# A change to a kernel

A Trainium2 kernel in raw Bass. Each change is traced through the code before it is run; then its result is given, and at the end why.

## The inputs

From the reference program:

~~~python
D_MODEL = 1024
BATCH = 1
SEQ = 256
DEPTH = 2
HEAD_DIM = 64
CHUNK = 64
Q_BLOCK = 128
N_HEADS_A = 8
N_HEADS_B = 8
N_HEADS_C = 8
N_HEADS_D = 8
N_KV_D = 2
LEFT_CHUNKS_C = 8
REL_CLIP = 128
WINDOW_D = 128
WINDOW_CHUNKS_D = WINDOW_D // CHUNK
D_FF = 2816
D_PLE = 256
EPS = 1e-6
NEG = -1e30
A_W = N_HEADS_A * HEAD_DIM
B_W = N_HEADS_B * HEAD_DIM
C_W = N_HEADS_C * HEAD_DIM
D_W = N_HEADS_D * HEAD_DIM
KV_W = N_KV_D * HEAD_DIM
MIX_EVEN = A_W + B_W
MIX_ODD = C_W + D_W
IN_EVEN = 3 * A_W + N_HEADS_A + 3 * B_W
IN_ODD = 3 * C_W + D_W + 2 * KV_W
kernel_name = 'hybrid_streaming_fox_sb_chunk_swa'
_drawn_inputs = setup_inputs
def setup_inputs(seed: int = 0) -> dict:
    key = jax.random.key(seed)
    ks = jax.random.split(key, 24)
    f32 = jnp.float32
    ne = (DEPTH + 1) // 2
    no = DEPTH // 2
    def w(k, shape, fan_in):
        return jax.random.normal(k, shape, f32) * fan_in ** -0.5
    def gain(k, shape):
        return 1.0 + 0.01 * jax.random.normal(k, shape, f32)
    return {
        'x': jax.random.normal(ks[0], (BATCH, SEQ, D_MODEL), f32),
        'p': jax.random.normal(ks[1], (DEPTH, BATCH, SEQ, D_PLE), f32),
        'ln_ffn1': gain(ks[2], (DEPTH, D_MODEL)),
        'w_ffn1_gu': w(ks[3], (DEPTH, D_MODEL, 2 * D_FF), D_MODEL),
        'w_ffn1_down': w(ks[4], (DEPTH, D_FF, D_MODEL), D_FF),
        'ln_mix': gain(ks[5], (DEPTH, D_MODEL)),
        'w_in_even': w(ks[6], (ne, D_MODEL, IN_EVEN), D_MODEL),
        'b_forget': 1.0 + 5.0 * jax.random.uniform(ks[7], (ne, N_HEADS_A), f32),
        'w_out_even': w(ks[8], (ne, MIX_EVEN, D_MODEL), MIX_EVEN),
        'w_in_odd': w(ks[9], (no, D_MODEL, IN_ODD), D_MODEL),
        'rel_bias': 0.1 * jax.random.normal(ks[10], (no, N_HEADS_C, 2 * REL_CLIP + 1), f32),
        'sinks': 0.5 * jax.random.normal(ks[11], (no, N_HEADS_D), f32),
        'w_out_odd': w(ks[12], (no, MIX_ODD, D_MODEL), MIX_ODD),
        'ln_ffn2': gain(ks[13], (DEPTH, D_MODEL)),
        'w_ffn2_gu': w(ks[14], (DEPTH, D_MODEL, 2 * D_FF), D_MODEL),
        'w_ffn2_down': w(ks[15], (DEPTH, D_FF, D_MODEL), D_FF),
        'ln_ple': gain(ks[16], (DEPTH, D_MODEL)),
        'w_ple_gate': w(ks[17], (DEPTH, D_MODEL, D_MODEL), D_MODEL),
        'w_ple_proj': w(ks[18], (DEPTH, D_PLE, D_MODEL), D_PLE),
        'ln_final': gain(ks[19], (D_MODEL,)),
    }
def setup_inputs(seed=0):
    import zlib
    import numpy as np
    out = dict(_drawn_inputs(seed))
    spreads = {}
    factors = {'ln_ffn1': 8.0,
     'ln_mix': 8.0,
     'rel_bias': 31.774,
     'sinks': 7.806,
     'ln_ffn2': 8.0,
     'ln_ple': 64.0,
     'ln_final': 32.215}
    for name, (base, spread) in spreads.items():
        noise = np.random.default_rng([zlib.crc32(name.encode()), seed]).standard_normal(out[name].shape)
        drawn = base * np.exp(spread * noise) if base else spread * noise
        out[name] = __import__('jax').numpy.asarray(drawn.astype(out[name].dtype))
    for name, factor in factors.items():
        out[name] = (out[name] * factor).astype(out[name].dtype)
    return out
~~~

## The kernel

This version passes the check below. Parts that the changes do not touch are left out, as marked.

~~~python
from contextlib import ExitStack
import concourse.bass as bass
from concourse import mybir
ALU = mybir.AluOpType
ACT = mybir.ActivationFunctionType
AX_X = mybir.AxisListType.X
F32 = mybir.dt.float32
F32R = mybir.dt.float32r
BF16 = mybir.dt.bfloat16
I32 = mybir.dt.int32
P = 128
D_MODEL, SEQ, D_FF, D_PLE, DEPTH = 1024, 256, 2816, 256, 2
HD = 64
HEADS = 8
# ... lines 15 to 17 left out
KD = D_MODEL // P
KF = D_FF // P
KPLE = D_PLE // P
TOK = SEQ // P
EPS = 1e-6
BIG = 1e30
RING = 4
CH = KD * 256
CH_DOWN = (KF // 2) * P
LOGITS = 3 * P
MAGIC = 0x5F3759DF
NO_SIGN = 0x7FFFFFFF
SCALE = HD ** -0.5
class Phase:
    def __init__(self, kind, layer, which, c0, chunks, units):
        self.kind, self.layer, self.which, self.c0, self.chunks = kind, layer, which, c0, chunks
        self.unit = units
def plan():
    phases, c = [], 0
    for layer in range(DEPTH):
        for kind, which, chunks, unit in (
            ("gu", 0, 2 * KF // 2, CH // 2), ("down", 0, 2 * KD, CH_DOWN // 2),
            ("in", 0, 12 if layer == 0 else 9, CH // 2), ("out", 0, 4, CH // 2),
            ("gu", 1, 2 * KF // 2, CH // 2), ("down", 1, 2 * KD, CH_DOWN // 2),
            ("proj", 0, 1, CH // 2), ("gate", 0, 4, CH // 2),
        ):
# ... lines 44 to 46 left out
def in_tiles(layer):
    tiles = []
    chunk = 0
    for group in range(2):
        neg = not (layer == 0 and group == 1)
        scale = -SCALE if neg else SCALE
        if layer == 1 and group == 1:
            tiles.append((chunk, 0, "k", 4, 1.0))
            for t in range(TOK):
                tiles.append((chunk, P, "vd", t, 1.0))
            chunk += 1
            for j in range(2):
                for n in range(2):
                    tiles.append((chunk, n * P, "q", 4 + 2 * j + n, scale))
                chunk += 1
            break
        for what in "qkv":
            for j in range(2):
                for n in range(2):
                    if what == "v":
                        tiles.append((chunk, 0, "v", (group, j, n), 1.0))
                    else:
# ... lines 69 to 74 stand in the diff
        if ph.kind == "down":
            ends += [T + r // 2 + 1 for r in range(ph.chunks)]
            T += KD
        elif ph.kind == "in":
            tiles = in_tiles(ph.layer)
# ... lines 80 to 87 stand in the diff
    return ends
def trunk(nc, x, p, ln_ffn1, w_ffn1_gu, w_ffn1_down, ln_mix, w_in_even, b_forget, w_out_even, w_in_odd,
          rel_bias, sinks, w_out_odd, ln_ffn2, w_ffn2_gu, w_ffn2_down, ln_ple, w_ple_gate, w_ple_proj,
          ln_final, out):
    phases, n_chunks = plan()
    n_ffn = 0
    for ph in phases:
        if ph.kind == "gu":
# ... lines 96 to 101 left out
    with ExitStack() as ctx:
        def sb(name, shape, dt):
            return ctx.enter_context(nc.sbuf_tensor(name, shape, dt))
        def sem(name):
            return ctx.enter_context(nc.semaphore(name))
        xT = sb("xT", [P, KD, SEQ], F32)
# ... lines 108 to 110 left out
        with ExitStack() as region:
            osp = region.enter_context(nc.sbuf_tensor("osp", [P, KD, 2, SEQ], F32R))
            qT = region.enter_context(nc.sbuf_tensor("qT", [P, 8, SEQ], F32))
            kT = region.enter_context(nc.sbuf_tensor("kT", [P, 8, SEQ], F32))
            vN = region.enter_context(nc.sbuf_tensor("vN", [P, TOK, 2 * GROUP_W], F32))
            onat = region.enter_context(nc.sbuf_tensor("onat", [P, 2, TOK, P], F32))
        with ExitStack() as region:
            hankel = region.enter_context(nc.sbuf_tensor("hankel", [P, HEADS, 257], F32))
        with ExitStack() as region:
            xin = region.enter_context(nc.sbuf_tensor("xin", [P, TOK, D_MODEL], F32))
            gin = region.enter_context(nc.sbuf_tensor("gin", [P, P], F32))
            proj = region.enter_context(nc.sbuf_tensor("proj", [P, KD, SEQ], F32))
            yT = region.enter_context(nc.sbuf_tensor("yT", [P, KD, SEQ], F32))
            yN = region.enter_context(nc.sbuf_tensor("yN", [P, TOK, D_MODEL], F32))
            rel_sb = region.enter_context(nc.sbuf_tensor("rel_sb", [HEADS, 3 * P], F32))
        hff = sb("hff", [P, KF, 2, SEQ], F32R)
        with ExitStack() as region:
            xsB = region.enter_context(nc.sbuf_tensor("xsB", [P, KD, 2, SEQ], F32R))
        with ExitStack() as region:
            pin = region.enter_context(nc.sbuf_tensor("pin", [P, TOK, D_PLE], F32))
            psp = region.enter_context(nc.sbuf_tensor("psp", [P, KPLE, 2, SEQ], F32R))
        bias = sb("bias", [P, HEADS, LOGITS], F32)
        probs = sb("probs", [P, 2, LOGITS], F32)
        probsT = sb("probsT", [P, 2, LOGITS], F32)
        bias_swa = sb("bias_swa", [P, 2, LOGITS], F32)
        mask_causal = sb("mask_causal", [P, LOGITS], F32)
# ... lines 137 to 146 left out
        silu = sb("silu", [P, SEQ], F32)
        hidden = sb("hidden", [P, SEQ], F32)
        tile_b = sb("tile_b", [P, 2, SEQ], F32)
        tile_s = sb("tile_s", [P, SEQ], F32)
        sq = sb("sq", [P, 2, SEQ], F32)
        sqsum = sb("sqsum", [P, SEQ], F32)
        rstd = sb("rstd", [P, SEQ], F32)
        rdiag = sb("rdiag", [P, TOK, P], F32)
        var = sb("var", [P, 2], F32)
        nhalf = sb("nhalf", [P, 2], F32)
        rcol = sb("rcol", [P, 2], F32)
        rtmp = sb("rtmp", [P, 2], F32)
# ... lines 159 to 170 left out
        ps = ctx.enter_context(nc.psum_tensor("ps", [P, 8, 512], F32))
        BANK_OT, BANK_S, BANK_PT, BANK_O = 3, 4, 6, 7
        BANK_COL, BANK_ROW = 7, 6
# ... lines 174 to 176 left out
        tile_done = sem("tile_done")
        in_x, in_g, in_p, in_small = sem("in_x"), sem("in_g"), sem("in_p"), sem("in_small")
        in_rel, rel_out, rel_back, rel_ext = sem("in_rel"), sem("rel_out"), sem("rel_back"), sem("rel_ext")
        consts = sem("consts")
        dist_abs, dist_done = sem("dist_abs"), sem("dist_done")
        gains_t, gains_ready = sem("gains_t"), sem("gains_ready")
        gu_b, gu_sum, gu_norm = sem("gu_b"), sem("gu_sum"), sem("gu_norm")
        gu_silu, gu_prod, gu_hi, gu_lo = sem("gu_silu"), sem("gu_prod"), sem("gu_hi"), sem("gu_lo")
        tb_ready, ts_ready = sem("tb_ready"), sem("ts_ready")
        resid, xs_hi, xs_lo = sem("resid"), sem("xs_hi"), sem("xs_lo")
        sq_ready, sq_added = sem("sq_ready"), sem("sq_added")
        col_done, row_done = sem("col_done"), sem("row_done")
        nstep, rcol_ready, rdiag_ready, rstd_ready = sem("nstep"), sem("rcol_ready"), sem("rdiag_ready"), sem("rstd_ready")
        qkv_ready = sem("qkv_ready")
        wf_hi, wf_lo, fl_done, f_step, f_act = sem("wf_hi"), sem("wf_lo"), sem("fl_done"), sem("f_step"), sem("f_act")
        fcum_done, fk_done, bias_ready = sem("fcum_done"), sem("fk_done"), sem("bias_ready")
        f_biased = sem("f_biased")
        chunk_bias = sem("chunk_bias")
        swa_bias = sem("swa_bias")
        k_swapped = sem("k_swapped")
        scores_done, logits_ready = sem("scores_done"), sem("logits_ready")
        exp_done, pt_done, pt_ready = sem("exp_done"), sem("pt_done"), sem("pt_ready")
        sb_abs, sb_e, sb_log, sb_sp, incl_done, sb_a = sem("sb_abs"), sem("sb_e"), sem("sb_log"), sem("sb_sp"), sem("incl_done"), sem("sb_a")
        pv_done, o_step, o_ready = sem("pv_done"), sem("o_step"), sem("o_ready")
# ... lines 201 to 207 stand in the diff
            return 4 * (f // 2 % 2) + f % 2
        def gain(norm, m):
            col = (norm % 4) * DEPTH * KD + (norm // 4) * KD + m if norm < 4 * DEPTH else 4 * DEPTH * KD + m
            return gains[:, col:col + 1]
        def stream(norm):
            return xsB if norm == 4 else xsA
# ... lines 214 to 217 left out
        def head_q(g):
            _, group, h = heads[g]
            r = HD * (h % 2)
            return slice(r, r + HD), 4 * group + h // 2
# ... lines 222 to 226 left out
        def head_v(g):
            layer, group, h = heads[g]
# ... lines 229 to 234 stand in the diff
            at = [n for n, (_, _, what, idx, _) in enumerate(IN_TILES[layer]) if want(what, idx)]
            return len(IN_TILES[0]) * layer + max(at) + 1
        def weight_source(ph, r):
            i = ph.layer
            if ph.kind == "gu":
# ... lines 240 to 242 left out
            if ph.kind == "down":
                w = (w_ffn1_down, w_ffn2_down)[ph.which]
                m, half = r
# ... lines 246 to 260 left out
        def _(sp):
            def load(ph, r, c, lap=0):
# ... lines 263 to 265 left out
                dst = raw[:, c % RING, 0:k * n].rearrange("p (k n) -> p k n", k=k)
                sp.dma_start(dst, weight_source(ph, r)).then_inc(landed[c % RING], 16)
            x_rows = x[0].rearrange("(t p) d -> p t d", p=P)
            for t in range(TOK):
                sp.dma_start(xin[:, t, :], x_rows[:, t, :]).then_inc(in_x, 16)
            for n, g in enumerate((ln_ffn1, ln_mix, ln_ffn2, ln_ple)):
                rows = DEPTH * KD
                sp.dma_start(gin[n * rows:(n + 1) * rows, :], g.rearrange("l (k p) -> (l k) p", p=P)).then_inc(in_g, 16)
            sp.dma_start(gin[4 * DEPTH * KD:(4 * DEPTH + 1) * KD, :], ln_final.rearrange("(k p) -> k p", p=P)).then_inc(in_g, 16)
            for ph in phases:
                c0 = ph.c0
                if ph.kind == "gu":
                    for r in range(RING):
                        load(ph, (r // 2, r % 2), c0 + r)
                    with sp.Fori(0, (ph.chunks - RING - 2) // RING) as i:
                        for r in range(RING):
                            load(ph, (2 * i + (r + RING) // 2, r % 2), c0 + RING + r, lap=i)
                    for r in range(ph.chunks - 2, ph.chunks):
                        load(ph, (r // 2, r % 2), c0 + r)
                elif ph.kind == "down":
                    with sp.Fori(0, ph.chunks // RING) as i:
                        for r in range(RING):
                            load(ph, (2 * i + r // 2, r % 2), c0 + r, lap=i)
                else:
# ... lines 290 to 299 stand in the diff
            def const(ins):
                made[0] += 1
# ... lines 302 to 366 left out
        def _(act):
# ... lines 368 to 379 left out
            def advance(to):
                while ptr[0] < min(to, 2 * n_chunks):
                    split_unit(ptr[0], phase_of(ptr[0]))
                    ptr[0] += 1
# ... lines 384 to 394 left out
            def gate_up(ph):
                T0, F0, c0 = state["T"], ph.F0, ph.c0
# ... lines 397 to 417 left out
                state["bank"] = 0
            def second_half(bank, n=SEQ):
                T, E = state["T"], state["E"]
                act.wait_ge(tile_done, T + 1)
                if E >= 2:
                    act.wait_ge(ts_ready, E - 1)
                act.activation(tile_b[:, E % 2, 0:n], ps[:, bank, n:2 * n], ACT.Copy).then_inc(tb_ready, 1)
                state["T"] += 1
                state["E"] += 1
# ... lines 427 to 450 stand in the diff
            act.dma_start(rel_scratch.ap(), rel_sb[:]).then_inc(rel_out, 16)
            advance(2 * RING)
            def down(ph, norm):
# ... lines 454 to 460 stand in the diff
                    src = bass.AP(rel_scratch, 0, [[1, P], [3 * P, HEADS], [1, 257]])
# ... lines 462 to 468 stand in the diff
                    else:
                        advance(2 * (c + RING))
                    last = chunk
                    if ph.layer == 1 and what == "k" and idx == 4:
# ... lines 473 to 475 left out
                    if ph.layer == 0 and n == 0:
                        nc.scalar.preload_act_table_set("natural_log_exp_and_others")
                        act.wait_ge(f_step, 4)
                        act.activation(fa[:], fa[:], ACT.Exp, scale=-1.0).then_inc(f_act, 1)
                        act.wait_ge(f_act, 1)
                        act.activation(fa[:], fa[:], ACT.Ln, bias=1.0).then_inc(f_act, 1)
            def attention(layer):
                first = 2 * HEADS * layer
                n = 2 * HEADS
                for i in range(n + 3):
                    g = first + i
                    if i < n:
                        s, b = g % 2, soft_no[g]
                        if not is_sb[g]:
                            for t in range(TOK):
                                act.wait_ge(logits_ready, 2 * b + t + 1)
                                sl = slice(0, P) if t == 0 else slice(P, LOGITS)
                                act.activation(probs[:, s, sl], probs[:, s, sl], ACT.Exp, bias=negmax[:, s, t:t + 1],
                                               scale=-1.0, accum_out=rowsum[:, g % 4, t:t + 1]).then_inc(exp_done, 1)
# ... lines 495 to 499 left out
                        else:
                            k = stick_no[g]
                            act.wait_ge(sb_abs, k + 1)
                            act.activation(probs[:, s], probs[:, s], ACT.Exp, scale=-1.0).then_inc(sb_e, 1)
# ... lines 504 to 511 left out
                    if 3 <= i and (g - 3) % 2 == 1:
                        pair = (g - 3) // 2
                        act.wait_ge(ot_done, pair + 1)
                        act.activation(osp[:, pair % KD, 0, :], ps[:, BANK_OT, 0:SEQ], ACT.Copy).then_inc(os_hi, 1)
            def mixer_out(ph, norm):
                act.wait_ge(o_ready, 2 * HEADS * (ph.layer + 1))
                act.dma_start(pin[:], p[ph.layer, 0].rearrange("(t p) d -> p t d", p=P)).then_inc(in_p, 16)
                for m in range(KD):
                    second_half(m % 4)
                    advance(2 * (ph.c0 + m // 2 + RING) + m % 2)
# ... lines 522 to 538 stand in the diff
                    gate_up(ph)
                elif ph.kind == "down":
                    down(ph, norm)
                    norm += 1
                elif ph.kind == "in":
                    mixer_in(ph)
                    attention(ph.layer)
                elif ph.kind == "out":
# ... lines 547 to 554 stand in the diff
            def split_unit(u, ph, lap=0):
                c, half = u // 2, u % 2
                s, n = c % RING, ph.unit
                sl = slice(half * n, (half + 1) * n)
                dve.wait_ge(hi, u + 1 + 2 * RING * lap)
                dve.tensor_tensor(wsp[:, s, 1, sl], raw[:, s, sl], wsp[:, s, 0, sl].bitcast(F32), ALU.subtract).then_inc(lo, 1)
            def phase_of(u):
                return [ph for ph in phases if ph.c0 <= u // 2][-1]
            def advance(to):
                while ptr[0] < min(to, 2 * n_chunks):
                    split_unit(ptr[0], phase_of(ptr[0]))
                    ptr[0] += 1
            state = {"T": 0, "E": 0, "n": 0, "o": 0}
            def hidden_step(F, b, f, units):
                dve.wait_ge(gu_b, F + 1)
                dve.tensor_tensor(gate_n[:], ps[:, b:b + 3:2, 0:SEQ], tile_b[:], ALU.add).then_inc(gu_sum, 1)
                dve.wait_ge(gu_sum, F + GU_START + 1)
                dve.tensor_tensor(gate_n[:], gate_n[:], rstd[:].unsqueeze(1).broadcast_to([P, 2, SEQ]), ALU.mult).then_inc(gu_norm, 1)
# ... lines 573 to 601 left out
            def add_halves(bank, dst=None, n=SEQ):
                T, E = state["T"], state["E"]
                dve.wait_ge(tb_ready, E + 1)
                if dst is None and n_qkv[0]:
                    dve.wait_ge(qkv_ready, n_qkv[0])
                dve.tensor_tensor(tile_s[:, 0:n] if dst is None else dst, ps[:, bank, 0:n], tile_b[:, E % 2, 0:n],
                                  ALU.add).then_inc(ts_ready, 1)
                state["T"] += 1
                state["E"] += 1
                dve.wait_ge(ts_ready, E + 1)
            def low_part(norm, m):
                R = KD * norm + m
                if norm == 8:
                    return
                dve.wait_ge(xs_hi, R + 1)
                xs = stream(norm)
                dve.wait_ge(resid, R + 1)
                dve.scalar_tensor_tensor(xs[:, m, 1, :], xT[:, m], gain(norm, m), xs[:, m, 0, :].bitcast(F32),
                                         ALU.mult, ALU.subtract).then_inc(xs_lo, 1)
            def inverse_root(norm):
                def step(ins):
                    state["n"] += 1
                    ins.then_inc(nstep, 1)
                    dve.wait_ge(nstep, state["n"])
                dve.wait_ge(col_done, norm + 1)
                step(dve.tensor_scalar(var[:], ps[:, BANK_COL, 0:TOK], 1.0 / D_MODEL, EPS, ALU.mult, ALU.add))
# ... lines 628 to 637 stand in the diff
                    dve.tensor_scalar(rdiag[:, t], ident[:], rcol[:, t:t + 1], None, ALU.mult).then_inc(rdiag_ready, 1)
                dve.wait_ge(row_done, norm + 1)
# ... lines 640 to 646 stand in the diff
            dve.tensor_copy(gains[:], ps[:, 6, 0:(4 * DEPTH + 1) * KD]).then_inc(gains_ready, 1)
            dve.wait_ge(gains_ready, 1)
# ... lines 649 to 655 stand in the diff
            dve.wait_ge(wf_hi, 1)
# ... lines 657 to 663 stand in the diff
                    dve.scalar_tensor_tensor(xT[:, m], tile_s[:], 0.5, xT[:, m], ALU.mult, ALU.add).then_inc(resid, 1)
# ... lines 665 to 671 stand in the diff
                dve.tensor_copy(fa[:], fp[:, :, 1, :]).then_inc(f_step, 1)
                dve.wait_ge(f_step, 2)
                for t in range(TOK):
                    last = dve.tensor_tensor(fl[:, t], fp[:, t, 0, :], fa[:, t], ALU.add)
                last.then_inc(f_step, 1)
                dve.wait_ge(f_step, 3)
                for t in range(TOK):
                    last = dve.scalar_tensor_tensor(fl[:, t], fl[:, t], rcol[:, t:t + 1], bf[:], ALU.mult, ALU.add)
                last.then_inc(f_biased, 1)
                dve.wait_ge(f_biased, 1)
                dve.tensor_scalar(fa[:].bitcast(I32), fl[:].bitcast(I32), NO_SIGN, None, ALU.bitwise_and).then_inc(f_step, 1)
                dve.wait_ge(f_act, 2)
                dve.scalar_tensor_tensor(logf[:], fl[:], 0.0, fa[:], ALU.min, ALU.subtract).then_inc(f_step, 1)
            def mixer_in(ph, norm):
                last = None
                base = len(IN_TILES[0]) * ph.layer
# ... lines 688 to 696 stand in the diff
                        dst = (qT if what == "q" else kT)[:, idx, :]
                        dve.scalar_tensor_tensor(dst, tile_s[:], scale, rstd[:], ALU.mult, ALU.mult).then_inc(qkv_ready, 1)
                    elif what == "v":
                        group, j, t = idx
                        dve.tensor_scalar(vN[:, t, GROUP_W * group + 256 * j:GROUP_W * group + 256 * (j + 1)], tile_s[:],
                                          rcol[:, t:t + 1], None, ALU.mult).then_inc(qkv_ready, 1)
                    else:
                        dve.tensor_scalar(vN[:, idx, GROUP_W:GROUP_W + P], tile_s[:, 0:P], rcol[:, idx:idx + 1], None,
                                          ALU.mult).then_inc(qkv_ready, 1)
                    n_qkv[0] += 1
# ... lines 707 to 712 stand in the diff
                        dve.wait_ge(f_step, 6)
                    if ph.layer == 0 and 4 <= n < 4 + HEADS:
# ... lines 715 to 717 left out
                        dve.scalar_tensor_tensor(bias[:, h, 0:P], fk[:, 0:P], fcum[:, 0, h:h + 1], mask_causal[:, 0:P],
                                                 ALU.subtract, ALU.add)
                        dve.scalar_tensor_tensor(bias[:, h, P:], fk, fcum[:, 1, h:h + 1], mask_causal[:, P:],
                                                 ALU.subtract, ALU.add).then_inc(bias_ready, 1)
            def attention(layer):
# ... lines 723 to 726 left out
                for i in range(n + 3):
                    g = first + i
                    s = g % 2
                    if i < n:
                        _, group, h = heads[g]
                        dve.wait_ge(scores_done, g + 1)
                        S = ps[:, BANK_S + s, 0:LOGITS]
# ... lines 734 to 757 left out
                    if 2 <= i <= n + 1:
                        q = g - 2
                        _, group, h = heads[q]
                        O = ps[:, BANK_O, 0:TOK * HD].rearrange("p (t d) -> p t d", t=TOK)
# ... lines 762 to 768 left out
                        else:
                            def step(ins):
                                state["o"] += 1
                                ins.then_inc(o_step, 1)
                                dve.wait_ge(o_step, state["o"])
# ... lines 774 to 781 left out
                            for t in range(TOK):
                                last = dve.tensor_scalar(dst[:, t], O[:, t], rinv[:, slot, t:t + 1], None, ALU.mult)
                            last.then_inc(o_ready, 1)
                    if i < n and is_sb[g]:
                        dve.wait_ge(sb_log, stick_no[g] + 1)
                        dve.scalar_tensor_tensor(probs[:, s], S, 0.0, probs[:, s], ALU.max, ALU.add).then_inc(sb_sp, 1)
# ... lines 788 to 792 left out
            def mixer_out(ph, norm):
                for m in range(KD):
                    add_halves(m % 4)
                    dve.tensor_tensor(xT[:, m], tile_s[:], xT[:, m], ALU.add).then_inc(resid, 1)
                    advance(2 * (ph.c0 + m // 2 + RING) + m % 2)
                    low_part(norm, m)
# ... lines 799 to 819 stand in the diff
                    inverse_root(norm - 1)
                    gate_up(ph)
                elif ph.kind == "down":
                    down(ph, norm)
                    norm += 1
                elif ph.kind == "in":
                    mixer_in(ph, norm - 1)
                    attention(ph.layer)
                elif ph.kind == "out":
# ... lines 829 to 843 stand in the diff
            reader = {}
            def reuse(bank):
                if bank in reader:
                    pe.wait_ge(*reader[bank])
            def product(bank, weights, moving, first, last, ready=None):
                whi, wlo = weights
                if ready is not None:
                    pe.wait_ge(*ready)
                if last:
                    pe.matmul(ps[:, bank, 0:SEQ], wlo, moving[:, 0, :], start=False, stop=False, skip_group_check=True)
                mm = pe.matmul(ps[:, bank, :], whi, moving[:], start=first, stop=last)
                if not last:
                    pe.matmul(ps[:, bank, 0:SEQ], wlo, moving[:, 0, :], start=False, stop=False, skip_group_check=True)
                return mm
            def chunk_w(slot, k, col, width=256):
                base = k * width + col
                return wsp[:, slot, 0, base:base + P], wsp[:, slot, 1, base:base + P]
            def tile8(bank, slot, col, xs, xs_base=None, sem_=None):
                for k in range(KD):
                    ready = (sem_, xs_base + k + 1) if xs_base is not None else None
                    mm = product(bank, chunk_w(slot, k, col), xs[:, k], k == 0, k == KD - 1, ready)
                mm.then_inc(tile_done, 1)
                return mm
            def column_sums(norm):
                pe.wait_ge(sq_added, KD * (norm + 1))
                if norm == 2:
                    pe.wait_ge(o_ready, 2 * HEADS)
                if norm == 6:
                    pe.wait_ge(o_ready, 4 * HEADS)
                for t in range(TOK):
                    mm = pe.matmul(ps[:, BANK_COL, t:t + 1], sqsum[:, t * P:(t + 1) * P], cumtri[:, 2 * P - 1:2 * P],
                                   start=True, stop=True)
                mm.then_inc(col_done, 1)
# ... lines 877 to 883 left out
            def chunk_ready(c, lap=0):
                pe.wait_ge(lo, 2 * c + 2 + 2 * RING * lap)
# ... lines 886 to 911 left out
            def done_tile(bank):
                state["E"] += 1
                reader[bank] = (ts_ready, state["E"])
# ... lines 915 to 937 left out
            def token_tile(bank, n, t, xs, weights):
                for k in range(KD):
# ... lines 940 to 943 left out
                    mm = pe.matmul(bank[:, 0:2 * n], xs[:, k, 0, t * P:(t + 1) * P], w, start=k == 0, stop=k == KD - 1)
# ... lines 945 to 948 left out
            def forget_logits(xs):
                pe.wait_ge(wf_lo, 1)
                for t in range(TOK):
                    mm = token_tile(ps[:, BANK_O, 2 * HEADS * t:2 * HEADS * (t + 1)], HEADS, t, xs, lambda k: wf[:, :, k, :])
                mm.then_inc(fl_done, 1)
# ... lines 954 to 964 left out
                pe.matmul(ps[:, bank, 0:SEQ], logf[:, 0, h:h + 1].broadcast_to([P, P]), cumtri[:], start=False, stop=True,
                          skip_group_check=True).then_inc(fk_done, 1)
# ... lines 967 to 973 stand in the diff
                        tile8(bank, c % RING, col, xs, KD * norm if n == 0 else None, xs_lo)
                    else:
                        t, w = (idx[2], 256) if what == "v" else (idx, P)
                        view = wsp[:, c % RING, :, 0:KD * 256].rearrange("p s (k n) -> p s k n", k=KD)
                        token_tile(ps[:, bank, :], w, t, xs, lambda k: view[:, :, k, col:col + w]).then_inc(tile_done, 1)
# ... lines 979 to 984 stand in the diff
                    if ph.layer == 0 and n == 3:
                        forget_sums()
# ... lines 987 to 991 left out
            def scores(g):
                layer, group, h = heads[g]
                s, (rows, qt), kt = g % 2, head_q(g), head_k(g)
                S = ps[:, BANK_S + s]
# ... lines 996 to 1000 left out
                if not is_sb[g]:
                    for t, sl, keys in ((0, slice(0, P), P), (1, slice(P, LOGITS), SEQ)):
                        mm = pe.matmul(S[:, sl], qT[rows, qt, t * P:(t + 1) * P], kT[rows, kt, 0:keys], start=True, stop=True)
                else:
# ... lines 1005 to 1007 left out
                    mm = pe.matmul(S[:, 2 * P:LOGITS], kT[rows, kt, P:SEQ], qT[rows, qt, P:SEQ], start=False, stop=True,
# ... lines 1009 to 1026 left out
            def values(g):
# ... lines 1028 to 1035 left out
                O = ps[:, BANK_O]
# ... lines 1037 to 1069 left out
            def mixer_out(ph):
                for m in range(KD):
                    bank, c = m % 4, ph.c0 + m // 2
                    chunk_ready(c)
                    reuse(bank)
                    tile8(bank, c % RING, (m % 2) * P, osp, KD * ph.layer if m == 0 else None, os_lo)
                    done_tile(bank)
                    if m == 5:
                        pe.wait_ge(in_p, 16 * (ph.layer + 1))
                        for k in range(KPLE):
                            for t in range(TOK):
# ... lines 1081 to 1105 stand in the diff
            pe.transpose(ps[:, 6, 0:G], gin[0:G, :], ident[0:G, 0:G]).then_inc(gains_t, 1)
            pe.wait_ge(in_x, 16 * TOK)
            for m in range(KD):
                if m >= 4:
                    pe.wait_ge(resid, m - 3)
                for t in range(TOK):
                    mm = pe.transpose(ps[:, m % 4, t * P:(t + 1) * P], xin[:, t, m * P:(m + 1) * P], ident[:])
                mm.then_inc(tile_done, 1)
                reader[m % 4] = (resid, m + 1)
            norm = 0
            for n, ph in enumerate(phases):
# ... lines 1117 to 1121 left out
                elif ph.kind == "in":
                    mixer_in(ph, norm)
                    attention(ph.layer, norm)
                elif ph.kind == "out":
                    mixer_out(ph)
                    norm += 1
# ... lines 1128 to 1143 stand in the diff
def kernel(**inputs):
    import numpy as _np
# ... lines 1146 to 1150 left out
    for name in _INS:
        a = _np.ascontiguousarray(inputs[name])
        arrays[f"in_{name}_dram"] = a
        args.append(nc.dram_tensor(f"in_{name}_dram", a.shape, _mybir.dt.from_np(a.dtype), kind="ExternalInput").ap())
    args.append(nc.dram_tensor("out_0_dram", (1, SEQ, D_MODEL), _mybir.dt.float32, kind="ExternalOutput").ap())
# ... lines 1156 to 1158 left out
~~~

## The check

Each version is built for the chip and then run in the instruction-level simulator with its race detector on. The run must end, and the outputs must be finite and agree with the reference within bounds. A version can fail by a data race, a semaphore race, a deadlock, NaN or inf, wrong values, a read of memory that it has not written, or a refusal by the build. The simulator fills memory that was never written with NaN and refuses most reads of bytes that still belong to an earlier tile.

## Change 1, to the kernel above

~~~diff
--- before.py
+++ after.py
@@ -69,6 +69,10 @@
                         tiles.append((chunk, n * P, what, 4 * group + 2 * j + n, scale if what == "q" else 1.0))
                 chunk += 1
     return tiles
+PLE_TILES = [("p", 0), ("p", 1), ("g", 0), ("p", 2), ("p", 3), ("g", 1), ("g", 2), ("p", 4), ("p", 5), ("g", 3),
+             ("p", 6), ("p", 7), ("g", 4), ("g", 5), ("g", 6), ("g", 7)]
+def ple_bank(kind, m):
+    return m % 4 if kind == "g" else 4 + m % 2
 def chunk_ends(phases):
     ends, T = [], KD
     for ph in phases:
@@ -80,8 +84,10 @@
             ends += [T + sum(t[0] <= r for t in tiles) for r in range(ph.chunks)]
             T += len(tiles)
         elif ph.kind == "proj":
-            ends.append(T + KD)
-            T += KD
+            ends.append(T + PLE_TILES.index(("p", KD - 1)) + 1)
+        elif ph.kind == "gate":
+            ends += [T + PLE_TILES.index(("g", 2 * r + 1)) + 1 for r in range(ph.chunks)]
+            T += len(PLE_TILES)
         else:
             ends += [T + 2 * r + 2 for r in range(ph.chunks)]
             T += 2 * ph.chunks
@@ -201,7 +207,7 @@
         ot_done, os_hi, os_lo = sem("ot_done"), sem("os_hi"), sem("os_lo")
         p_t, p_hi, p_lo = sem("p_t"), sem("p_hi"), sem("p_lo")
         proj_ready, g_norm, g_sig, g_prod = sem("proj_ready"), sem("g_norm"), sem("g_sig"), sem("g_prod")
-        y_ready, y_out, stored = sem("y_ready"), sem("y_out"), sem("stored")
+        y_ready, y_turned, y_low, y_high, stored = sem("y_ready"), sem("y_turned"), sem("y_low"), sem("y_high"), sem("stored")
         N_CONSTS = 21
         GU_START = 2
         def gu_bank(f):
@@ -229,6 +235,7 @@
             return GROUP_W * group + HD * (h // 4 if layer == 1 and group == 1 else h)
         IN_TILES = [in_tiles(layer) for layer in range(DEPTH)]
         FIRST_SLOT = (12, 8)
+        PLE_UNITS = {"p": (1, 1, 1, 0, 0, 0, 0, 1), "g": (0, 1, 0, 0, 1, 1, 2, 0)}
         def in_bank(n):
             return n % 4 if n < 8 else (n - 8) % 3
         def qkv_count(layer, want):
@@ -290,10 +297,12 @@
                     for r in range(ph.chunks):
                         load(ph, r, c0 + r)
             out_rows = out[0].rearrange("(t p) d -> p t d", p=P)
-            for t in range(TOK):
-                sp.wait_ge(y_out, 2 * (t + 1))
-                sp.dma_start(out_rows[:, t, :], yN[:, t, :]).then_inc(stored, 16)
-            sp.wait_ge(stored, 16 * TOK)
+            for half, written in enumerate((y_low, y_high)):
+                for t in range(TOK):
+                    sp.wait_ge(written, t + 1)
+                    sl = slice(512 * half, 512 * (half + 1))
+                    sp.dma_start(out_rows[:, t, sl], yN[:, t, sl]).then_inc(stored, 16)
+            sp.wait_ge(stored, 2 * 16 * TOK)
         @block.gpsimd
         def _(pool):
             made = [0]
@@ -427,24 +436,25 @@
             def new_stream(norm, m):
                 R = KD * norm + m
                 act.wait_ge(resid, R + 1)
-                if norm == 8:
-                    act.activation(yT[:, m], xT[:, m], ACT.Copy, scale=gain(norm, m)).then_inc(y_ready, 1)
-                else:
+                if norm < 8:
                     act.activation(stream(norm)[:, m, 0, :], xT[:, m], ACT.Copy, scale=gain(norm, m)).then_inc(xs_hi, 1)
                 if R >= 2:
                     act.wait_ge(sq_added, R - 1)
                 act.activation(sq[:, R % 2], xT[:, m], ACT.Square).then_inc(sq_ready, 1)
+                if norm == 8:
+                    act.activation(yT[:, m], xT[:, m], ACT.Copy, scale=gain(norm, m)).then_inc(y_ready, 1)
             for t in range(1):
                 act.dma_start(wf_raw[:], w_in_even[0].rearrange("(k p) n -> p k n", p=P)[:, :, 3 * GROUP_W:3 * GROUP_W + HEADS]).then_inc(in_small, 16)
                 act.dma_start(bf[:], b_forget.broadcast_to([P, HEADS])).then_inc(in_small, 16)
                 act.dma_start(nsink[:], sinks.broadcast_to([P, HEADS])).then_inc(in_small, 16)
                 act.wait_ge(consts, N_CONSTS)
                 act.dma_start(rel_sb[:, 0:2 * REL_CLIP + 1], rel_bias[0]).then_inc(in_rel, 16)
-            advance(4)
             state["T"] += KD
             act.wait_ge(gains_ready, 1)
             for m in range(KD):
                 new_stream(0, m)
+                if m >= KD - 4:
+                    advance(m + 5 - KD)
             act.wait_ge(in_small, 48)
             act.activation(wf[:, 0], wf_raw[:], ACT.Copy).then_inc(wf_hi, 1)
             act.wait_ge(rel_ext, 1)
@@ -454,7 +464,8 @@
                 for m in range(KD):
                     second_half(m % 2)
                     new_stream(norm, m)
-                    advance(2 * (ph.c0 + 2 * m + 6))
+                    if m < KD - 1:
+                        advance(2 * (ph.c0 + 2 * m + 6))
             def mixer_in(ph):
                 if ph.layer == 1:
                     act.wait_ge(tile_done, state["T"])
@@ -462,7 +473,7 @@
                     act.dma_start(hankel[:], src).then_inc(rel_back, 16)
                 last = None
                 for n, (chunk, col, what, idx, scale) in enumerate(IN_TILES[ph.layer]):
-                    second_half(n % 3, P if what == "vd" else SEQ)
+                    second_half(in_bank(n), P if what == "vd" else SEQ)
                     c = ph.c0 + chunk
                     if chunk == last:
                         advance(2 * (c + RING) + 1)
@@ -522,17 +533,18 @@
                     new_stream(norm, m)
                 act.wait_ge(p_t, ph.layer + 1)
                 act.activation(psp[:, :, 0, :], ps[:, 5, :].rearrange("p (k t) -> p k t", k=KPLE), ACT.Copy).then_inc(p_hi, 1)
-            def ple(ph_proj, ph_gate, norm):
+            def ple(ph_proj, norm):
                 layer = ph_proj.layer
-                for m in range(KD):
-                    second_half(m % 4)
-                advance(2 * (ph_proj.c0 + RING + 1))
-                for m in range(KD):
-                    second_half(m % 4)
-                    advance(2 * (ph_gate.c0 + m // 2 + RING) + m % 2)
-                    act.wait_ge(g_norm, KD * layer + m + 1)
-                    act.activation(silu[:], tile_s[:], ACT.Sigmoid).then_inc(g_sig, 1)
-                    new_stream(norm, m)
+                advance(2 * (ph_proj.c0 + 2))
+                for kind, m in PLE_TILES:
+                    second_half(ple_bank(kind, m))
+                    if kind == "g":
+                        act.wait_ge(g_norm, KD * layer + m + 1)
+                        act.activation(silu[:], tile_s[:], ACT.Sigmoid).then_inc(g_sig, 1)
+                        if m:
+                            new_stream(norm, m - 1)
+                    advance(ptr[0] + PLE_UNITS[kind][m])
+                new_stream(norm, KD - 1)
             norm = 1
             for n, ph in enumerate(phases):
                 if ph.kind == "gu":
@@ -547,8 +559,12 @@
                     mixer_out(ph, norm)
                     norm += 1
                 elif ph.kind == "proj":
-                    ple(ph, phases[n + 1], norm)
+                    ple(ph, norm)
                     norm += 1
+            act.wait_ge(rcol_ready, 9)
+            for t in range(TOK):
+                act.wait_ge(y_turned, TOK + t + 1)
+                act.activation(yN[:, t, 512:1024], ps[:, t, :], ACT.Copy, scale=rcol[:, t:t + 1]).then_inc(y_high, 1)
         @block.vector
         def _(dve):
             ptr = [0]
@@ -628,10 +644,15 @@
                 step(dve.tensor_scalar(rcol[:].bitcast(I32), var[:].bitcast(I32), 1, None, ALU.logical_shift_right))
                 step(dve.tensor_scalar(rcol[:].bitcast(I32), rcol[:].bitcast(I32), -1.0, float(MAGIC), ALU.mult, ALU.add))
                 step(dve.tensor_scalar(nhalf[:], var[:], -0.5, None, ALU.mult))
-                for _ in range(3):
+                for _ in range(2):
                     step(dve.tensor_tensor(rtmp[:], rcol[:], rcol[:], ALU.mult))
                     step(dve.tensor_tensor(rtmp[:], rtmp[:], nhalf[:], ALU.mult))
                     step(dve.scalar_tensor_tensor(rcol[:], rtmp[:], 1.5, rcol[:], ALU.add, ALU.mult))
+                step(dve.tensor_tensor(rtmp[:], rcol[:], rcol[:], ALU.mult))
+                step(dve.tensor_tensor(rtmp[:], rtmp[:], nhalf[:], ALU.mult))
+                last = dve.scalar_tensor_tensor(rcol[:], rtmp[:], 1.5, rcol[:], ALU.add, ALU.mult)
+                last.then_inc(rcol_ready, 1)
+                dve.wait_ge(rcol_ready, norm + 1)
                 if norm == 8:
                     return
                 for t in range(TOK):
@@ -640,7 +661,6 @@
                 dve.tensor_scalar(rstd[:], ps[:, BANK_ROW, 0:SEQ], -1.0, None, ALU.mult).then_inc(rstd_ready, 1)
                 dve.wait_ge(rstd_ready, norm + 1)
             dve.memset(rtmp[:], 0.0).then_inc(gu_sum, GU_START)
-            advance(1)
             dve.wait_ge(consts, N_CONSTS)
             dve.tensor_scalar(dist_swa[:].bitcast(I32), dist_swa[:].bitcast(I32), NO_SIGN, None, ALU.bitwise_and).then_inc(dist_abs, 1)
             dve.wait_ge(gains_t, 1)
@@ -649,7 +669,12 @@
             for m in range(KD):
                 dve.wait_ge(tile_done, m + 1)
                 dve.tensor_copy(xT[:, m], ps[:, m % 4, 0:SEQ]).then_inc(resid, 1)
-                low_part(0, m)
+                if m:
+                    low_part(0, m - 1)
+                if m >= KD - 2:
+                    advance(m + 3 - KD)
+            low_part(0, KD - 1)
+            advance(4)
             state["T"] = KD
             dve.wait_ge(in_small, 48)
             dve.tensor_scalar(nsink[:], nsink[:], -1.0, None, ALU.mult).then_inc(f_step, 1)
@@ -657,7 +682,6 @@
             dve.tensor_tensor(wf[:, 1], wf_raw[:], wf[:, 0].bitcast(F32), ALU.subtract).then_inc(wf_lo, 1)
             dve.wait_ge(in_rel, 16)
             dve.tensor_copy(rel_sb[:, 257:], rel_sb[:, 256:257].broadcast_to([HEADS, 3 * P - 257])).then_inc(rel_ext, 1)
-            advance(2 * RING)
             def down(ph, norm):
                 for m in range(KD):
                     add_halves(m % 2)
@@ -665,7 +689,8 @@
                     if m < KD - 1:
                         advance(ptr[0] + 1)
                     low_part(norm, m)
-                    advance(2 * (ph.c0 + 2 * m + 6))
+                    if m < KD - 1:
+                        advance(2 * (ph.c0 + 2 * m + 6))
             def forget_gate():
                 fp = ps[:, BANK_O, 0:TOK * 2 * HEADS].rearrange("p (t s h) -> p t s h", t=TOK, s=2)
                 dve.wait_ge(fl_done, 1)
@@ -688,9 +713,7 @@
                 for n, (chunk, col, what, idx, scale) in enumerate(IN_TILES[ph.layer]):
                     if n == 0:
                         inverse_root(norm)
-                        if ph.layer == 0:
-                            forget_gate()
-                    bank = n % 3
+                    bank = in_bank(n)
                     w = P if what == "vd" else SEQ
                     add_halves(bank, n=w)
                     if what in "qk":
@@ -707,6 +730,8 @@
                     c = ph.c0 + chunk
                     advance(2 * (c + RING) + (chunk == last))
                     last = chunk
+                    if ph.layer == 0 and n == 0:
+                        forget_gate()
                     if ph.layer == 0 and n == 3:
                         dve.wait_ge(fcum_done, 1)
                         dve.tensor_copy(fcum[:], ps[:, BANK_O, 0:TOK * HEADS].rearrange("p (t h) -> p t h", t=TOK)).then_inc(f_step, 1)
@@ -799,21 +824,25 @@
                 dve.wait_ge(p_hi, ph.layer + 1)
                 dve.tensor_tensor(psp[:, :, 1, :], ps[:, 5, :].rearrange("p (k t) -> p k t", k=KPLE),
                                   psp[:, :, 0, :].bitcast(F32), ALU.subtract).then_inc(p_lo, 1)
-            def ple(ph_proj, ph_gate, norm):
+            def ple(ph_proj, norm):
                 layer = ph_proj.layer
-                for m in range(KD):
-                    add_halves(m % 4, dst=proj[:, m])
-                advance(2 * (ph_proj.c0 + RING + 1))
-                inverse_root(norm - 1)
-                for m in range(KD):
-                    add_halves(m % 4)
-                    dve.tensor_tensor(tile_s[:], tile_s[:], rstd[:], ALU.mult).then_inc(g_norm, 1)
-                    advance(2 * (ph_gate.c0 + m // 2 + RING) + m % 2)
-                    dve.wait_ge(g_sig, KD * layer + m + 1)
-                    dve.tensor_tensor(silu[:], silu[:], proj[:, m], ALU.mult).then_inc(g_prod, 1)
-                    dve.wait_ge(g_prod, KD * layer + m + 1)
-                    dve.tensor_tensor(xT[:, m], xT[:, m], silu[:], ALU.add).then_inc(resid, 1)
-                    low_part(norm, m)
+                advance(2 * (ph_proj.c0 + 2))
+                for kind, m in PLE_TILES:
+                    if (kind, m) == ("g", 0):
+                        inverse_root(norm - 1)
+                    if kind == "p":
+                        add_halves(ple_bank(kind, m), dst=proj[:, m])
+                    else:
+                        add_halves(ple_bank(kind, m))
+                        dve.tensor_tensor(tile_s[:], tile_s[:], rstd[:], ALU.mult).then_inc(g_norm, 1)
+                        if m:
+                            low_part(norm, m - 1)
+                        dve.wait_ge(g_sig, KD * layer + m + 1)
+                        dve.tensor_tensor(silu[:], silu[:], proj[:, m], ALU.mult).then_inc(g_prod, 1)
+                        dve.wait_ge(g_prod, KD * layer + m + 1)
+                        dve.tensor_tensor(xT[:, m], xT[:, m], silu[:], ALU.add).then_inc(resid, 1)
+                    advance(ptr[0] + PLE_UNITS[kind][m])
+                low_part(norm, KD - 1)
             norm = 1
             for n, ph in enumerate(phases):
                 if ph.kind == "gu":
@@ -829,15 +858,12 @@
                     mixer_out(ph, norm)
                     norm += 1
                 elif ph.kind == "proj":
-                    ple(ph, phases[n + 1], norm)
+                    ple(ph, norm)
                     norm += 1
             inverse_root(8)
             for t in range(TOK):
-                for half in range(2):
-                    n = 2 * t + half
-                    dve.wait_ge(tile_done, state["T"] + n + 1)
-                    dve.tensor_scalar(yN[:, t, 512 * half:512 * (half + 1)], ps[:, n, :], rcol[:, t:t + 1], None,
-                                      ALU.mult).then_inc(y_out, 1)
+                dve.wait_ge(y_turned, t + 1)
+                dve.tensor_scalar(yN[:, t, 0:512], ps[:, 4 + t, :], rcol[:, t:t + 1], None, ALU.mult).then_inc(y_low, 1)
         @block.tensor
         def _(pe):
             state = {"E": 0}
@@ -967,7 +993,7 @@
             def mixer_in(ph, norm):
                 xs = stream(norm)
                 for n, (chunk, col, what, idx, scale) in enumerate(IN_TILES[ph.layer]):
-                    bank, c = n % 3, ph.c0 + chunk
+                    bank, c = in_bank(n), ph.c0 + chunk
                     chunk_ready(c)
                     reuse(bank)
                     if what in "qk":
@@ -979,6 +1005,7 @@
                     done_tile(bank)
                     if n == 0:
                         column_sums(norm)
+                    if n == 2:
                         spread_rows(norm)
                         if ph.layer == 0:
                             forget_logits(xs)
@@ -1081,25 +1108,24 @@
                                 mm = pe.transpose(ps[:, 5, k * SEQ + t * P:k * SEQ + (t + 1) * P], pin[:, t, k * P:(k + 1) * P], ident[:])
                         mm.then_inc(p_t, 1)
             def ple(ph_proj, ph_gate, norm):
-                c = ph_proj.c0
-                chunk_ready(c)
-                pe.wait_ge(p_lo, ph_proj.layer + 1)
-                for m in range(KD):
-                    reuse(m % 4)
-                    for k in range(KPLE):
-                        mm = product(m % 4, chunk_w(c % RING, k, m * P, D_MODEL), psp[:, k], k == 0, k == KPLE - 1)
-                    mm.then_inc(tile_done, 1)
-                    done_tile(m % 4)
-                    if m == 5:
+                for kind, m in PLE_TILES:
+                    bank = ple_bank(kind, m)
+                    c = ph_proj.c0 if kind == "p" else ph_gate.c0 + m // 2
+                    chunk_ready(c)
+                    reuse(bank)
+                    if kind == "p":
+                        if m == 0:
+                            pe.wait_ge(p_lo, ph_proj.layer + 1)
+                        for k in range(KPLE):
+                            mm = product(bank, chunk_w(c % RING, k, m * P, D_MODEL), psp[:, k], k == 0, k == KPLE - 1)
+                        mm.then_inc(tile_done, 1)
+                    else:
+                        tile8(bank, c % RING, (m % 2) * P, stream(norm), KD * norm if m == 0 else None, xs_lo)
+                    done_tile(bank)
+                    if (kind, m) == ("g", 0):
                         column_sums(norm)
-                for m in range(KD):
-                    c = ph_gate.c0 + m // 2
-                    chunk_ready(c)
-                    reuse(m % 4)
-                    tile8(m % 4, c % RING, (m % 2) * P, stream(norm), KD * norm if m == 0 else None, xs_lo)
-                    if m == 0:
+                    if (kind, m) == ("g", 2):
                         spread_rows(norm)
-                    done_tile(m % 4)
             pe.wait_ge(consts, N_CONSTS)
             pe.wait_ge(in_g, 16 * 5)
             G = (4 * DEPTH + 1) * KD
@@ -1128,16 +1154,18 @@
                 elif ph.kind == "proj":
                     ple(ph, phases[n + 1], norm)
                     norm += 1
-            column_sums(8)
-            for t in range(TOK):
-                for half in range(2):
-                    bank = 2 * t + half
+            def result(half):
+                for t in range(TOK):
+                    bank = (4, 0)[half] + t
                     reuse(bank)
                     for j in range(4):
                         m = 4 * half + j
                         pe.wait_ge(y_ready, m + 1)
                         mm = pe.transpose(ps[:, bank, j * P:(j + 1) * P], yT[:, m, t * P:(t + 1) * P], ident[:])
-                    mm.then_inc(tile_done, 1)
+                    mm.then_inc(y_turned, 1)
+            result(0)
+            column_sums(8)
+            result(1)
 _INS = ['x', 'p', 'ln_ffn1', 'w_ffn1_gu', 'w_ffn1_down', 'ln_mix', 'w_in_even', 'b_forget', 'w_out_even', 'w_in_odd',
         'rel_bias', 'sinks', 'w_out_odd', 'ln_ffn2', 'w_ffn2_gu', 'w_ffn2_down', 'ln_ple', 'w_ple_gate', 'w_ple_proj',
         'ln_final']
~~~

### Trace

1. The diff in order.
- `PLE_TILES`, `ple_bank`: eight proj tiles (banks 4, 5) interleaved with eight gate tiles (banks 0 to 3). `chunk_ends` follows this order.
- `y_out` is replaced by `y_turned`, `y_low`, `y_high`. `PLE_UNITS` gives weight units to split per tile. SP stores `yN` by halves.
- ACT: `yT` is written after `sq`. Start-up `advance` calls move. The last `advance` of `down` is dropped. `mixer_in` uses `in_bank`. `ple` is rewritten with `new_stream(norm, m - 1)` inside it. A tail writes `yN[512:1024]`.
- DVE: `rcol_ready` is attached to the last Newton step. Start-up, `down`, the place of `forget_gate`, `ple` and the `y_low` tail change.
- PE: `in_bank`; `spread_rows` and `forget_logits` move to n == 2; `ple` is interleaved; `result(0)`, `column_sums(8)`, `result(1)` form the tail.

2. Does PE reach n == 2 of `mixer_in` while DVE sits in `inverse_root`? The last `down` advance is at m=6, to 2*(c0+18). `down` has 16 chunks, so that is two chunks into "in". Tiles n=0,1 use chunk 0 and n=2 uses chunk 1, whose `chunk_ready` wants exactly 2*c0_in + 4. `column_sums` follows n=0, so `col_done` arrives and DVE produces `rdiag`. PE needs no DVE add for banks 1 and 2 of the current phase. `spread_rows` then releases `row_done`. No cycle.

3. Forget logits go into bank 7, where the column sums were. `inverse_root` reads `ps[:, BANK_COL, 0:TOK]` before it makes `rdiag`, and `spread_rows` stands in front of `forget_logits` on PE; its body is left out, though `row_done` needs `rdiag` as its operand. DVE performs `forget_gate` after the n=0 add; `f_step` still runs 2, 3, 4, 5, and ACT waits for 4 at n == 0. The sequence of values is unchanged.

4. Bank 3 now serves n=3 and n=7. The attention output bank is also 3, but its first use follows many later tiles. The fk bank is in left-out lines and is not guessed. The layer 0 mixer has 24 tiles, the last in bank (23-8)%3 = 0.

5. Weight supply in `ple`, in units counted from the proj chunk: 4 at entry; p0 5, p1 6, g0 6, p2 7, p3 7, g1 8, held at 8 through p6, p7 9, g4 10, g5 11, g6 13. Gate chunk j needs 4+2j: g2 wants 6 (has 7 or more), g4 wants 8 (has 9), g6 wants 10 (has 11). Gate chunk 3 lives in proj's slot, split only at p7 and g4, and the proj end is the index of p7 plus 1. The supply closes. `gate_up` now starts from other pointers (DVE 4 at start-up, 3 after `ple`); its body is left out.

6. PSUM in `ple`: column sums go to bank 7, row spread to bank 6, tiles to banks 0 to 5. `done_tile` registers a reader for each. p0 and p1 overwrite banks 4 and 5, whose earlier readers were gate-up tiles, covered by PE's `gu_lo` waits in `down`. Bank 5's `pin` transposes were read before `p_lo`, on which p0 waits.

7. SBUF lifetimes in `ple`. `proj` is in the third region, and `hff` is allocated after all three regions close, over the same bytes. p0's add follows `tile_done` of p0, which PE issues behind every `down` matmul, so `proj` overwrites a dead `hff`.

8. The other shared region: `xsB` is opened in a `with ExitStack() as region`, which closes; then `pin` and `psp` are opened in a second one. Both start at the end of `hff`. Bytes per partition from that base:
- `xsB[P, KD, 2, SEQ]`: 2*256*4 = 2048 per m, so m=0 is 0..2047, m=1 is 2048..4095, m=2 is 4096..6143.
- `pin`: 2*256*4 = 2048, at 0..2047.
- `psp[P, KPLE, 2, SEQ]`: 2*2048 = 4096, at 2048..6143.
So `xsB[:, 1]` is exactly `psp[:, 0]`, and `xsB[:, 2]` is exactly `psp[:, 1]`.

9. Who writes `xsB`? `stream(4)` returns it. Norm starts at 1 and rises after down, out, down and ple: layer 0 gives 1, 2, 3, then `ple` has norm 4. Its gate tiles read `stream(3)` = `xsA`, and `new_stream(4, ...)` writes `xsB`. In the old order all eight proj tiles had reached `tile_done`, and ACT had taken them in `second_half`, before `new_stream(4, 0)`. Nothing read `psp` after that.

10. The new order around the write is g0, p2, p3, g1, g2, p4, p5, g3, p6, p7. ACT at g1 calls `new_stream(4, 0)`: bytes 0..1023, in `pin`, dead by then. ACT at g2 calls `new_stream(4, 1)`, `act.activation(stream(norm)[:, m, 0, :], ...)`, bytes 2048..3071, which are `psp[:, 0, 0, :]`, the high part for k=0. PE still has p4, p5, p6 and p7, each reading `psp[:, k]` as moving operand.

11. Does a wait order the write against p4? ACT has waited for `tile_done` of g2, then `g_norm`, then `resid` of m=1 (and `sq_added` for the square). None counts p4. PE before p4 waits for proj's `chunk_ready`, `spread_rows`' inputs, and `reuse(4)`, the `ts_ready` of p2. None counts `xs_hi` of m=1, nor holds ACT back until p4 has read. The Trainium skill's overview says engines run in parallel and synchronise only through semaphores. The write and the read are unordered.

12. Do later tiles escape? p6 needs `reuse(4)` = `ts_ready` of p4, whose add waits for ACT's `second_half(p4)`, issued after `new_stream(4, 1)` on ACT's FIFO. So p6 reads new stream data in place of the high part of `p` on any schedule, unless the run stopped earlier. DVE's `low_part(4, 1)` at g2 strikes `psp[:, 0, 1]`, and m=2 at g3 strikes `psp[:, 1]`. Values would be wrong too.

13. The tail: `y_turned` counts 1, 2 for banks 4, 5 and 3, 4 for banks 0, 1; DVE and ACT wait on matching values, and `rcol_ready` 9 covers `rcol` on ACT. `yT` and `yN` lie at separate offsets. This closes.

14. Weighing: the forecast is an unordered overlap of ACT's `xsB[:, 1, 0]` write with PE's `psp[:, 0]` read in tile p4 of layer 0. The race detector should meet it before the outputs are compared; wrong values from p6 and p7 rank second. The left-out `gate_up` start is only a residual doubt.

Verdict before the run: it fails with a data race (chance of passing: 5 in 100).

### Result

The version failed with a data race.

~~~text
RaceCondition: Single-core race (core 0)
WRITE(xsB) without proper synchronization with prior op READ(psp) which is PE instruction #2942, but this WRITE is only synchronized with PE instructions through #2936.
Prior Instruction I-7878 :  PE Matmult out=[dt.float32@ps_set+2560:[[4096, 128], [1, 256]]] in=[dt.float32r@psp_set:[[1024, 128], [1, 256]], dt.float32r@wsp_set+2688:[[16384, 128], [1, 128]]] start_tensor_calc=False stop_tensor_calc=False tile_size=(128, 128) tile_position=(0, 0) 
Current Instruction I-1833 : ACT Activation wait:S[resid]>=34 out=[dt.float32r@xsB_set+512:[[4096, 128], [1, 256]]] in=[dt.float32@xT_set+256:[[2048, 128], [1, 256]], 0, dt.float32@gains_set+9:[[72, 128], [1, 1]], 0] func=ActivationFunctionType.Copy  update:S[xs_hi]++1
~~~

## Trying a fix

Steps 8 to 12 found it. ACT's I-1833 waits for `resid` 34, hence norm 4, m=1; `xsB_set+512` is `xsB[:, 1, 0]`, the bytes of `psp[:, 0, 0]`. PE's #2942 still reads `psp` into `ps_set+2560`, bank 5, while only #2936 is covered. A repair must give `psp` bytes overwritten after p7: slots m=3 and m=4.

~~~diff
--- before.py
+++ after.py
@@ -135,4 +135,5 @@
         with ExitStack() as region:
             pin = region.enter_context(nc.sbuf_tensor("pin", [P, TOK, D_PLE], F32))
+            psp_gap = region.enter_context(nc.sbuf_tensor("psp_gap", [P, 2, 2, SEQ], F32))
             psp = region.enter_context(nc.sbuf_tensor("psp", [P, KPLE, 2, SEQ], F32R))
         bias = sb("bias", [P, HEADS, LOGITS], F32)
~~~

`psp` moves to bytes 6144..10239, exactly `xsB[:, 3:5]`. Both halves of m=3 are first written at g4, behind its `tile_done`, which follows p7 on PE. The new place is still inside `bias` (12288 bytes), whose readers precede `o_ready`, and below the 16384-byte end of `xsB`, so no total grows. The remaining risk is a fault after this point, in layer 1 or the output tail. Chance of passing: 84 in 100.

The patched version deadlocked.

~~~text
DeadlockException: Deadlock detected!
simulate(): machine quiescent with 6 timeline(s) still parked — deadlock:
  Core 0: PE waits for DVE, DVE waits for PE.
  The program has branches, so an instruction said to be still to come may never run.
  Core 0: PE is stuck at I-8030 (EventSemaphore, just before kernel.py:881): lo (Sem105) is 197 and must be >= 198. DVE I-4441 (TensorTensor, kernel.py:577) would add 1, but comes 2 instructions after I-4438, where DVE is stuck; 136 more instructions would add to it.
  Core 0: DVE is stuck at I-4438 (TensorScalarPtr, kernel.py:662): row_done (Sem135) is 4 and must be >= 5. PE I-8050 (Matmult, kernel.py:909) would add 1, but comes 18 instructions after I-8030, where PE is stuck; 3 more instructions would add to it.
[cut]
~~~

### A second try, on top of the first

The race on `psp` no longer shows; a fault it hid does. In the part before the cut, PE waits for `lo` 198 (it is 197) and DVE for `row_done` 5, so DVE is in `inverse_root(4)`. Layer 0 has 97 chunks, so 198 is layer 1's second gate-up chunk, four units in. `ple` enters at 4 and `PLE_UNITS` adds 4 for p and 5 for g: 13, less the ten of proj and gate, leaves 3. The old `ple` left 7, as `mixer_out` still does; start-up gives DVE 4. PE's 18 instructions up to `row_done` likely include the tile that needs the unit. Step 5 counted the 3 but not its effect. Let both engines supply more; four units at g7 restore 7.

~~~diff
--- before.py
+++ after.py
@@ -237,5 +237,5 @@
         IN_TILES = [in_tiles(layer) for layer in range(DEPTH)]
         FIRST_SLOT = (12, 8)
-        PLE_UNITS = {"p": (1, 1, 1, 0, 0, 0, 0, 1), "g": (0, 1, 0, 0, 1, 1, 2, 0)}
+        PLE_UNITS = {"p": (1, 1, 1, 0, 0, 0, 0, 1), "g": (0, 1, 0, 0, 1, 1, 2, 4)}
         def in_bank(n):
             return n % 4 if n < 8 else (n - 8) % 3
~~~

ACT and DVE share the table, so both enter gate-up 7 units in, as after `mixer_out`, which already ran in layer 0. The last unit takes gate chunk 3's slot; g7's `tile_done` precedes it and matches the entry in `chunk_ends`. DVE raises `resid` before these units, so ACT's last `new_stream` is not blocked. Layer 1's `ple` is capped by `2 * n_chunks`. Layer 1's mixer and the output tail have not yet run. Chance of passing: 86 in 100.

The patched version passed the check.

The passing run confirms both cures. The first hunk was run alone and deadlocked; the second was not run without the first, and the patched version was not run on a chip. The first try's "must give" is too strong: holding both `new_stream` and `low_part` back behind p7 would also do. The second leaned on PE's left-out `gate_up`; an `advance` in front of DVE's printed `inverse_root(norm - 1)` is likely another place for the units. ACT and DVE now split four units before their last `xs_hi` and `xs_lo`.

## Why change 1 failed

Buffers of successive regions share bytes. Engines are ordered only by semaphores, says the Trainium skill's architecture page. The old `ple` took all eight proj tiles before any `new_stream`. Second rule: PE's road to `row_done` may need no unit that DVE splits after waiting for it; the old seven units ensured that. On a chip, p4 and p5 could read overwritten data, p6 and p7 do by the code's order (not run).

The trace in hindsight. The forecast was right on the race. Steps 8 to 11 decided it: the byte overlay, then the missing wait between `new_stream(4, 1)` and the later proj reads. The message names p5's read, where step 11 argued from p4; both are unordered. Step 5 is false in "g2 wants 6 (has 7 or more)": DVE stands in `inverse_root` at g0 with 6 units until `spread_rows`, which PE issues after g2, so exactly 6 are there and 6 suffice. The 3 units left for `gate_up`, called a residual doubt in step 14, were a second fault: the first try's run deadlocked on them, and the patched version, with 7, passed. Step 12's wrong values no longer threaten the patched version, as `psp` has moved. Steps 3, 4 and 5 leaned on left-out lines for `spread_rows`, the fk bank and `gate_up`.

To carry over. When tiles of two products are interleaved, lay out in bytes every buffer that shares the bytes of a closed region. Then check that each new early write to one waits for the last read of the other. Count the weight units handed to the next phase as well, at each wait in which the supplier waits for the consumer before it splits again.
